# A change to a kernel

A Trainium2 kernel in raw Bass. Each change is traced through the code before it is run; then its result is given, and at the end why.

## The inputs

From the reference program:

~~~python
D_MODEL = 1024
BATCH = 1
SEQ = 256
DEPTH = 2
GRID_W = 64
CTX_LEN = 256
HEAD_DIM = 64
ROPE_THETA = 10000.0
EPS = 1e-6
NEG = -1e30
N_MOD = 6
A_HEADS = 8
A_KV_HEADS = 2
A_BLOCK = 128
A_WINDOW = 128
B_HEADS = 8
NA_ROWS = 8
NA_COLS = 16
C_HEADS = 4
C_DK = 128
C_DV = 256
C_GATE_RANK = 16
C_GATE_TAU = 16.0
C_CHUNK = 64
PEER_HEADS = 8
PEER_NKEYS = 128
PEER_EXPERTS = PEER_NKEYS * PEER_NKEYS
PEER_QDIM = 256
PEER_HALF = PEER_QDIM // 2
PEER_TOPK = 16
PEER_BLOCK = 128
A_Q = A_HEADS * HEAD_DIM
A_KV = A_KV_HEADS * HEAD_DIM
B_W = B_HEADS * HEAD_DIM
C_K = C_HEADS * C_DK
C_V = C_HEADS * C_DV
KV_SPLITS = (A_KV, A_KV, B_W, B_W, C_K, C_V, 2 * C_GATE_RANK)
Q_SPLITS = (A_Q, B_W, C_K, C_V, 3 * D_MODEL)
N_KV_COLS = sum(KV_SPLITS)
IN_WIDTH = N_KV_COLS + sum(Q_SPLITS)
kernel_name = 'hybrid_dit_parallel_mixers_peer'
_drawn_inputs = setup_inputs
def setup_inputs(seed: int = 0) -> dict:
    key = jax.random.key(seed)
    ks = iter(jax.random.split(key, 40))
    def nrm(shape, scale):
        return jax.random.normal(next(ks), shape, jnp.float32) * scale
    D, Ly = D_MODEL, DEPTH
    return {
        'x': nrm((BATCH, SEQ, D), 1.0),
        'c': nrm((BATCH, D), 1.0),
        'ctx': nrm((BATCH, CTX_LEN, D), 1.0),
        'c_ctx': nrm((D,), 1.0),
        'w_mod': nrm((Ly, D, N_MOD * D), 0.5 * D ** -0.5),
        'b_mod': nrm((Ly, N_MOD * D), 0.02),
        'norm1': 1.0 + nrm((Ly, D), 0.05),
        'norm2': 1.0 + nrm((Ly, D), 0.05),
        'w_in': nrm((Ly, D, IN_WIDTH), D ** -0.5),
        'qn_a': 1.0 + nrm((Ly, HEAD_DIM), 0.05),
        'kn_a': 1.0 + nrm((Ly, HEAD_DIM), 0.05),
        'sink_a': nrm((Ly, A_HEADS), 0.5),
        'qn_b': 1.0 + nrm((Ly, HEAD_DIM), 0.05),
        'kn_b': 1.0 + nrm((Ly, HEAD_DIM), 0.05),
        'rpb_b': nrm((Ly, B_HEADS, 2 * NA_ROWS - 1, 2 * NA_COLS - 1), 0.1),
        'wa2_f': nrm((Ly, C_GATE_RANK, C_K), C_GATE_RANK ** -0.5),
        'ba_f': nrm((Ly, C_K), 0.1),
        'wa2_b': nrm((Ly, C_GATE_RANK, C_K), C_GATE_RANK ** -0.5),
        'ba_b': nrm((Ly, C_K), 0.1),
        'gn_c': 1.0 + nrm((Ly, C_DV), 0.05),
        'w_oa': nrm((Ly, A_Q, D), A_Q ** -0.5),
        'w_ob': nrm((Ly, B_W, D), B_W ** -0.5),
        'w_oc': nrm((Ly, C_V, D), C_V ** -0.5),
        'w_out': nrm((Ly, D, D), D ** -0.5),
        'w_pq': nrm((Ly, D, PEER_HEADS * PEER_QDIM), D ** -0.5),
        'pq_g': 1.0 + nrm((Ly, PEER_HALF), 0.05),
        'sub_keys': nrm((Ly, PEER_HEADS, 2, PEER_NKEYS, PEER_HALF), PEER_HALF ** -0.5),
        'peer_u': nrm((Ly, PEER_EXPERTS, D), D ** -0.5),
        'peer_v': nrm((Ly, PEER_EXPERTS, D), 0.5),
    }
def setup_inputs(seed=0):
    import zlib
    import numpy as np
    out = dict(_drawn_inputs(seed))
    spreads = {}
    factors = {'qn_a': 8.0,
     'kn_a': 8.0,
     'sink_a': 8.0,
     'qn_b': 8.0,
     'kn_b': 8.0,
     'rpb_b': 25.275,
     'ba_f': 5.478,
     'ba_b': 5.874,
     'gn_c': 4.322}
    for name, (base, spread) in spreads.items():
        noise = np.random.default_rng([zlib.crc32(name.encode()), seed]).standard_normal(out[name].shape)
        drawn = base * np.exp(spread * noise) if base else spread * noise
        out[name] = jnp.asarray(drawn.astype(out[name].dtype))
    for name, factor in factors.items():
        out[name] = (out[name] * factor).astype(out[name].dtype)
    return out
~~~

## The kernel

This version passes the check below. Parts that the changes do not touch are left out, as marked.

~~~python
from contextlib import ExitStack
import numpy as np
import concourse.bass as bass
from concourse import mybir
FP = mybir.dt.float32
I32 = mybir.dt.int32
U32 = mybir.dt.uint32
ALU = mybir.AluOpType
ACT = mybir.ActivationFunctionType
AX = mybir.AxisListType
P = 128
D = 1024
# ... lines 13 to 15 left out
NT = (SEQ + CTX) // P
LT = SEQ // P
GRID_W, NA_COLS = 64, 16
HD = 64
NEG = -1e30
EPS = 1e-6
CDK, CDV, CH = 128, 256, 4
TAU = 16.0
E_KEYS, E_HEADS, TOPK = 128, 8, 16
NEXP = E_KEYS * E_KEYS
PK = E_HEADS * TOPK
RING = 3
SLOT = 4096
# ... lines 29 to 35 stand in the diff
O_KC, O_VC, O_AC = 1280, 1792, 2816
O_QA, O_QB, O_QC, O_RC, O_G = 2848, 3360, 3872, 4384, 5408
KINDS = ["mod", "norm1", "attnA", "attnB", "gla0", "gla1", "merge", "norm2", "pick", "expert"]
# ... lines 39 to 44 stand in the diff
    units = []
    def add(run, name, cols, groups, engine):
        units.append(dict(run=run, name=name, layer=RUNS[run][1], cols=cols, groups=groups, engine=engine))
    for r, (kind, l) in enumerate(RUNS):
        nq = q_tiles(l)
        if kind == "attnA":
            add(r, "w_in", (O_KA, 256), NT, "act")
            add(r, "w_in", (O_QA, 512), nq, "act")
        elif kind == "attnB":
            add(r, "w_in", (O_KB, 512), NT, "act")
            add(r, "w_in", (O_QB, 512), nq, "act")
            add(r, "w_in", (O_VB, 512), NT, "act")
        elif kind in ("gla0", "gla1"):
            hp = int(kind[-1])
            add(r, "w_in", (O_AC, 32), 2, "act")
            add(r, "w_in", (O_KC + 256 * hp, 256), 2, "act")
            add(r, "w_in", (O_QC + 256 * hp, 256), 2, "act")
            add(r, "w_in", (O_VC + 512 * hp, 512), NT, "act")
            add(r, "w_in", (O_RC + 512 * hp, 512), nq, "act")
        elif kind == "merge":
            for br, name in enumerate(("w_oa", "w_ob", "w_oc")):
                for quarter in range(4):
                    add(r, name, (256 * quarter, 256), 4, "mix")
                    units[-1]["gate_col"] = O_G + D * br + 256 * quarter
            for half in range(2):
                add(r, "w_out", (512 * half, 512), nq, "dve")
        elif kind == "pick":
            add(r, "sub_keys", (0, 0), 4, "dve")
            for n in range(4):
                add(r, "w_pq", (512 * n, 512), 4, "act")
        if (kind, l) in MOD_AT:
            layer, which = MOD_AT[kind, l]
            for n in which:
                add(r, "w_mod", (512 * n, 512), 2, "act")
# ... lines 79 to 81 left out
def count_groups():
    order, seen = [], {"act": 0, "dve": 0}
    for u in UNITS:
        u["first"] = len(order)
        for j in range(u["groups"]):
# ... lines 87 to 90 left out
    for n, u in enumerate(UNITS):
        u["free_after"] = u["first"] + u["groups"]
# ... lines 93 to 96 left out
RUN_UNITS = [[n for n, u in enumerate(UNITS) if u["run"] == r and u["name"] != "w_mod"] for r in range(len(RUNS))]
RUN_MODS = [[n for n, u in enumerate(UNITS) if u["run"] == r and u["name"] == "w_mod"] for r in range(len(RUNS))]
# ... lines 99 to 101 left out
def signals(r):
    kind, l = RUNS[r]
    nq = q_tiles(l)
    na = len(ATT_UNITS[l])
    if kind == "mod":
        return dict(mod_small=1 if l == 0 else 0, mod_cols=1, mod_sig=1, mod_act_in=1)
    if kind in ("norm1", "norm2"):
        n = NT if kind == "norm1" else nq
        back = 2 * n if kind == "norm2" else 0
        return dict(norm_sq=1, norm_var=1, norm_std=1, norm_x=n, norm_T=2 * n + back, norm_h=2 * n, norm_tok=back)
    if kind in ("attnA", "attnB"):
        nbias = 4 * LT if kind == "attnB" else 0
        return dict(bias_turned=nbias, bias_ready=nbias, prep_var=NT, prep_std=NT, prep_qk=NT, qk_T=NT + nq, qk_copied=NT + nq,
                    scores=na, score_max=na, probs=na, probs_T=na, probs_copied=na, heads_out=nq,
                    heads_normed=nq, heads_T=nq, heads_copied=nq)
    if kind in ("gla0", "gla1"):
        return dict(gla_z=4, gla_soft=4, gla_zfree=4, gla_ready=1,
                    gla_diff=2 + LEVELS, gla_exp=4 + LEVELS, gla_fac=4 + LEVELS, gla_sg=nq,
                    gla_kT=6, gla_kcopied=6, gla_upd=6, gla_state=6,
                    gla_att=LEVELS + 1, gla_attfree=LEVELS + 1,
                    gla_o=nq, gla_osq=nq, gla_ovar=nq, gla_ostd=nq, gla_oy=nq, gla_oT=nq, gla_ocopied=nq)
# ... lines 123 to 134 stand in the diff
    bases, now = [], {}
    for r in range(len(RUNS)):
        bases.append(dict(now))
        for name, n in signals(r).items():
            now[name] = now.get(name, 0) + n
    return bases, now
BASES, TOTALS = signal_bases()
def backbone(nc, t, out):
    ctx = ExitStack()
    with ctx:
        def sb(name, shape, dt=FP):
            return ctx.enter_context(nc.sbuf_tensor(name, shape, dt))
        x_sb = sb("x_sb", [P, NT, D])
        hT = sb("hT", [P, KC, NT * P])
# ... lines 149 to 154 left out
        iota = sb("iota", [P, TOPK])
# ... lines 156 to 177 left out
        bank = [ctx.enter_context(nc.psum_tensor(f"bank{i}", [P, 512], FP)) for i in range(8)]
        sems = {name: ctx.enter_context(nc.semaphore(name)) for name in TOTALS}
        for name in ("const_in", "phase_end", "group_done", "evac_act", "evac_dve", "dve_chain", "act_chain",
                     "stage_in", "slots_granted", "diags_granted", "out_done", "arena_in"):
            sems[name] = ctx.enter_context(nc.semaphore(name))
        ring_in = [ctx.enter_context(nc.semaphore(f"ring_in{i}")) for i in range(RING)]
        row_in = [ctx.enter_context(nc.semaphore(f"row_in{i}")) for i in range(GB)]
        S = sems
        class At:
            def __init__(self, r):
                self.base = BASES[r]
            def __call__(self, name, n):
                assert n >= 1
                return self.base.get(name, 0) + n
# ... lines 192 to 239 left out
        def arena_gla():
# ... lines 241 to 250 left out
            return dict(
# ... lines 252 to 270 left out
        def arena_merge():
            a = carve()
            return dict(y=a(KC * NT * P).rearrange("p (k t) -> p k t", k=KC),
# ... lines 274 to 277 left out
        def junk_and_diag(z):
            return dict(junk=z.rearrange("p (b d) -> p b d", b=2),
                        diag=z[:, 0:DB * P].rearrange("p (b t) -> p b t", b=DB))
        def arena_peer():
            a = carve()
            tok, idx, gval, rstd = a(NT * D), a(NT * PK), a(NT * PK), a(64)
            rows = a(GB * D)
            return dict(tok=tok.rearrange("p (t d) -> p t d", t=NT),
                        idx=idx.bitcast(I32).rearrange("p (t k) -> p t k", t=NT),
                        gval=gval.rearrange("p (t k) -> p t k", t=NT), rstd=rstd,
                        rows=rows.rearrange("p (b d) -> p b d", b=GB),
                        skT=rows[:, 0:2048].rearrange("p (g n) -> p g n", g=16),
                        qT=rows[:, 2048:3072].rearrange("p (b k) -> p b k", b=2),
                        q2T=rows[:, 3072:4096].rearrange("p (b k) -> p b k", b=2),
                        gdiag=rows[:, 4096:6144].rearrange("p (s d) -> p s d", s=2),
                        **junk_and_diag(a(2 * D)), acc=a(D),
                        dots=a(PK), gel=a(PK), coef=a(PK), gb=a(2 * D).rearrange("p (s d) -> p s d", s=2),
                        stage=a(16).bitcast(I32),
                        s=oT[:, :, :].rearrange("p c (g n) -> p (c g) n", n=P)
                        .rearrange("p (t g) n -> p t g n", t=NT),
                        hot=hT[:, 0:4, :].rearrange("p c (m j) -> p (c m) j", j=TOPK),
                        cand=hT[:, 4:8, :].rearrange("p c (h m) -> p (c h) m", h=2),
                        tv=a(PK), tp=a(PK).bitcast(U32), gs=a(8),
                        ie=a(2 * PK).rearrange("p (w k) -> p w k", w=2),
                        sv=a(256).rearrange("p (g k) -> p g k", g=16),
                        si=a(256).bitcast(U32).rearrange("p (g k) -> p g k", g=16),
                        k12=a(256).bitcast(U32).rearrange("p (w k) -> p w k", w=2),
                        k12f=a(256).rearrange("p (w k) -> p w k", w=2))
        block = ctx.enter_context(nc.Block())
        def arena_in_count(r):
            return sum({"attnA": 1, "attnB": 17, "gla0": 5, "gla1": 5}.get(kind, 0) for kind, _ in RUNS[:r + 1])
# ... lines 309 to 312 left out
        def _(sp):
            for name, dst in (("ident", ident[:, :]), ("turn", turn[:, :]), ("iota", iota[:, :]),
                              ("cos", cos[:, :, :]), ("sin", sin[:, :, :])):
                sp.dma_start(dst, t[name]).then_inc(S["const_in"], 16)
            for n in range(len(UNITS)):
# ... lines 318 to 328 left out
                if n == 0:
                    for i, (name, half) in enumerate((("x", 0), ("x", 1), ("ctx", 0), ("ctx", 1))):
                        sp.dma_start(x_sb[:, i, :], t[name][0][P * half:P * (half + 1), :])\
# ... lines 332 to 338 left out
        def _(pool):
            arena_loads = [0]
            for r, (kind, l) in enumerate(RUNS):
# ... lines 342 to 347 left out
                elif kind == "attnA":
                    pool.dma_start(arena_attn(0)["mask"], t["mask_a"]).then_inc(S["arena_in"], 16)
                elif kind == "attnB":
                    a = arena_attn(1)
                    pool.dma_start(a["mask"], t["mask_b"]).then_inc(S["arena_in"], 16)
                    for qr in range(SEQ // GRID_W):
                        for kr in range(SEQ // GRID_W):
                            src = bass.AP(t["rpb_b"].tensor, l * 8 * 465 + (7 + kr - qr) * 31 + NA_COLS - GRID_W,
# ... lines 356 to 359 left out
                elif kind in ("gla0", "gla1"):
# ... lines 361 to 365 left out
                    for d, name in enumerate(("wa2_f", "wa2_b")):
                        pool.dma_start(g["w2"][:, d, :], t[name][l][:, 256 * hp:256 * (hp + 1)])\
                            .then_inc(S["arena_in"], 16)
                elif kind == "expert":
                    e = arena_peer()
                    nq = q_tiles(l)
# ... lines 372 to 380 stand in the diff
                                pool.tensor_copy(e["stage"][:, 8 * half:8 * half + 8],
                                                 e["idx"][:, i, bass.ds(it * 16 + 8 * half, 8)])\
                                    .then_inc(S["ex_stage"], 1)
                                pool.wait_ge(S["ex_stage"], it * 2 + stage_n)
                                for s in range(GB):
                                    pool.wait_ge(S["ex_used"], it * 16 + (first + 1 + s))
                                    pool.sem_inc(S["slots_granted"], 1)
                                    pool.indirect_dma_start(
                                        out=e["rows"][:, s, :], out_offset=None, in_=table,
                                        in_offset=bass.IndirectOffsetOnAxis(
                                            ap=e["stage"][:, 8 * half + s:8 * half + s + 1], axis=0),
                                    ).then_inc(row_in[s], 16)
                pool.drain().then_inc(S["phase_end"], 1)
        @block.tensor
        def _(pe):
            def open_group(n, j):
                if j == 0:
                    pe.wait_ge(ring_in[n % RING], UNITS[n]["loaded"])
                g = UNITS[n]["first"] + j
                if g >= 4:
                    engine, count = GROUPS[g - 4]
                    pe.wait_ge(S["evac_" + engine], count)
                return group_bank(n, j)
            def tokens_major(n, w, tiles):
                sv = slot_view(n)
                for i in range(tiles):
                    b = open_group(n, i)
                    for k in range(KC):
                        m = nc.tensor.matmul(b[:, 0:w], hT[:, k, P * i:P * (i + 1)], sv[:, k, 0:w],
# ... lines 410 to 417 left out
            def mod_turn(n):
                pe.wait_ge(S["evac_act"], GROUPS[UNITS[n]["first"]][1])
# ... lines 420 to 424 left out
            def gate_rows(diag, at):
                pe.wait_ge(S["gate_diag"], at("gate_diag", 1))
                for s in range(2):
                    for half in range(2):
                        nc.tensor.matmul(bank[4 + 2 * s + half][:, :], ones[:, :],
                                         diag[:, s, 512 * half:512 * (half + 1)], start=True, stop=True)\
                            .then_inc(S["gate_b"], 1)
            def features_major(n, j, c0, w, src, tokens):
                sv = slot_view(n)
                b = open_group(n, j)
                for k in range(KC):
                    m = nc.tensor.matmul(b[0:w, 0:tokens], sv[:, k, c0:c0 + w], src[:, k, 0:tokens],
                                         start=(k == 0), stop=(k == KC - 1))
                return m
            for r, (kind, l) in enumerate(RUNS):
# ... lines 440 to 453 left out
                elif kind in ("norm1", "norm2"):
                    a = arena_norm()
                    n = NT if kind == "norm1" else nq
                    for i in range(n):
                        pe.wait_ge(S["norm_x"], at("norm_x", i + 1))
                        for half in range(2):
# ... lines 460 to 479 left out
                elif kind in ("attnA", "attnB"):
# ... lines 481 to 511 left out
                    def scores(u):
                        i, h = ATT_UNITS[l][u]
                        half, qc = (h // 4, h % 4) if br == 0 else (h % 2, h // 2)
                        kch = 0 if br == 0 else qc
                        lo = 0 if i < LT else SEQ
                        rows = slice(HD * half, HD * (half + 1))
# ... lines 518 to 562 left out
                elif kind in ("gla0", "gla1"):
# ... lines 564 to 569 left out
                    for d in range(2):
                        pe.wait_ge(S["evac_act"], GROUPS[UNITS[ua]["first"] + 1][1])
# ... lines 572 to 594 left out
                    for n, (d, s) in enumerate(steps):
# ... lines 596 to 599 left out
                        if n == 0:
                            pe.wait_ge(S["evac_act"], GROUPS[UNITS[uv]["first"] + NT - 1][1])
# ... lines 602 to 651 left out
                elif kind == "merge":
# ... lines 653 to 667 left out
                    pe.wait_ge(S["evac_dve"], GROUPS[UNITS[n_last]["first"] + 3][1])
                    for n in u:
                        sv = slot_view(n)
# ... lines 671 to 676 left out
                elif kind == "pick":
                    a = arena_peer()
                    us, upq = units[0], units[1:]
                    sv = slot_view(us)
# ... lines 681 to 686 left out
                    def score(gr):
                        n, j = upq[gr // 4], gr % 4
                        pe.wait_ge(S["evac_act"], GROUPS[UNITS[n]["first"] + j][1])
                        if gr == 0:
                            pe.wait_ge(S["evac_dve"], GROUPS[UNITS[us]["first"] + 3][1])
                            pe.wait_ge(S["gate_copied"], at("gate_copied", 4))
                        if gr >= 3:
                            pe.wait_ge(S["pk_scopied"], at("pk_scopied", gr - 2))
# ... lines 695 to 701 left out
                        last.then_inc(S["pk_score"], 1)
# ... lines 703 to 708 left out
                elif kind == "expert":
                    e = arena_peer()
                    if l == 0:
                        pe.sem_inc(S["ex_sums"], DB)
                    used0 = BASES[r].get("ex_used", 0)
                    for i in range(nq):
# ... lines 715 to 717 left out
                        with pe.Fori(0, PK // 16) as it:
                            for n in range(16):
                                s = n % GB
                                pe.wait_ge(row_in[s], it * 32 + 16 * (used0 // GB + (2 * i + 1) * (PK // GB) + n // GB + 1))
                                pe.wait_ge(S["ex_diag"], it * 16 + at("ex_diag", i * PK + n + 1))
# ... lines 723 to 732 left out
        def _(act):
            chain = [0]
            def link(ins):
                chain[0] += 1
                ins.then_inc(S["act_chain"], 1)
                act.wait_ge(S["act_chain"], chain[0])
            def wait_group(n, j):
                act.wait_ge(S["group_done"], UNITS[n]["first"] + j + 1)
# ... lines 741 to 768 left out
            for r, (kind, l) in enumerate(RUNS):
# ... lines 770 to 782 left out
                elif kind in ("norm1", "norm2"):
# ... lines 784 to 792 left out
                    nc.scalar.activation(small[:, 8:8 + n], small[:, 4:4 + n], ACT.Sqrt).then_inc(S["norm_std"], 1)
# ... lines 794 to 798 left out
                elif kind in ("attnA", "attnB"):
# ... lines 800 to 815 left out
                    for i in range(NT):
                        act.wait_ge(S["prep_var"], at("prep_var", i + 1))
                        nh = (kw + (512 if i < nq else 0)) // HD
                        nc.scalar.activation(a["ss"][:, i, 0:nh], a["ss"][:, i, 0:nh], ACT.Sqrt).then_inc(S["prep_std"], 1)
# ... lines 820 to 859 left out
                elif kind in ("gla0", "gla1"):
# ... lines 861 to 911 left out
                    for lv in range(LEVELS):
                        act.wait_ge(S["gla_diff"], at("gla_diff", 3 + lv))
                        eq, ek = g["E"][lv % 2]
                        nc.scalar.activation(eq[:, 0:nq, :, :], eq[:, 0:nq, :, :], ACT.Exp, scale=sc)
                        nc.scalar.activation(ek[:, 0:nq, :, :], ek[:, 0:nq, :, :], ACT.Exp, scale=sc)\
# ... lines 917 to 932 left out
                    for i in range(nq):
                        act.wait_ge(S["gla_ovar"], at("gla_ovar", i + 1))
                        nc.scalar.activation(g["ss"][:, 8 + 2 * i:10 + 2 * i], g["ss"][:, 8 + 2 * i:10 + 2 * i],
                                             ACT.Sqrt).then_inc(S["gla_ostd"], 1)
# ... lines 937 to 944 left out
                elif kind == "merge":
# ... lines 946 to 948 left out
                    for q, n in enumerate(u):
# ... lines 950 to 952 left out
                        for c in range(2):
                            b = wait_group(n, 2 * c)
                            if m >= 2:
                                act.wait_ge(S["evac_dve"], GROUPS[UNITS[u[(m - 2) // 2]]["first"] + 2 * ((m - 2) % 2) + 1][1])
# ... lines 957 to 959 left out
                elif kind == "pick":
                    a = arena_peer()
                    if l + 1 < DEPTH:
                        small_loads(l + 1)
                    gate_diag(a["gdiag"], 5)
                    for gr in range(16):
                        b = wait_group(units[1 + gr // 4], gr % 4)
                        if gr >= 2:
# ... lines 968 to 981 stand in the diff
                        with act.Fori(0, PK // 16) as it:
                            for n in range(16):
                                act.wait_ge(S["ex_sums"], it * 16 + at("ex_sums", i * PK + n + 1))
                                act.sem_inc(S["diags_granted"], 1)
# ... lines 986 to 995 stand in the diff
            for z, val, _ in rows:
                last = v.max(val[:, 0:8], z)
            link(last)
            for z, val, place in rows:
                v.max_index(place[:, 0:8], val[:, 0:8], z)
            for z, val, _ in rows:
                last = v.match_replace(z, val[:, 0:8], z, -3.0e38)
            link(last)
            for z, val, _ in rows:
                last = v.max(val[:, 8:16], z)
            link(last)
            for z, val, place in rows:
                last = v.max_index(place[:, 8:16], val[:, 8:16], z)
            link(last)
        @block.vector
        def _(dve):
            chain = [0]
            v = nc.vector
            def link(ins):
                chain[0] += 1
                ins.then_inc(S["dve_chain"], 1)
                dve.wait_ge(S["dve_chain"], chain[0])
            def signal(ins, name, at, n):
                ins.then_inc(S[name], 1)
                dve.wait_ge(S[name], at(name, n))
            def wait_group(n, j):
                dve.wait_ge(S["group_done"], UNITS[n]["first"] + j + 1)
                return group_bank(n, j)
            def evac_count(n, j):
                return GROUPS[UNITS[n]["first"] + j][1]
            def mod_finish(k0, k1):
                last = v.tensor_tensor(mod_col[:, k0:k1, :, :].rearrange("p i k s -> p (i k) s"),
                                       mod_raw[:, KC * k0:KC * k1, :],
                                       par_col[:, 48 + KC * k0:48 + KC * k1].unsqueeze(2)
                                       .broadcast_to([P, KC * (k1 - k0), 2]), ALU.add)
                link(last)
                w = 0 if k0 == 0 else 1
# ... lines 1033 to 1077 stand in the diff
                nq_tok = nq * P
                units = RUN_UNITS[r]
                meet_before(dve, r)
                if kind == "mod":
                    m = arena_mod()
                    dve.wait_ge(S["mod_sig"], at("mod_sig", 1))
                    v.tensor_copy(par_col[:, :], bank[4][:, 0:96])
                    v.tensor_tensor(c_col[:, :, :], bank[4][:, 32:48].rearrange("p (s k) -> p s k", s=2),
                                    m["sig"].rearrange("p (s k) -> p s k", s=2), ALU.mult)\
# ... lines 1087 to 1092 left out
                elif kind in ("norm1", "norm2"):
# ... lines 1094 to 1097 left out
                    v.tensor_scalar(small[:, 4:4 + n], small[:, 0:n], 1.0 / D, EPS, ALU.mult, ALU.add)\
                        .then_inc(S["norm_var"], 1)
                    dve.wait_ge(S["norm_std"], at("norm_std", 1))
                    link(v.reciprocal(small[:, 12:12 + n], small[:, 8:8 + n]))
                    def normalise(i):
                        if i >= 2:
                            dve.wait_ge(S["norm_T"], at("norm_T", 2 * i - 2))
                        v.tensor_scalar(a["xn"][:, i % 2, :], x_sb[:, i, :], small[:, 12 + i:13 + i], None, ALU.mult)\
                            .then_inc(S["norm_x"], 1)
                    normalise(0)
                    for i in range(n):
# ... lines 1109 to 1111 left out
                        for half in range(2):
                            j = 2 * i + half
                            dve.wait_ge(S["norm_T"], at("norm_T", j + 1))
                            for c in range(4):
                                k = 4 * half + c
                                last = v.tensor_scalar(hT[:, k, P * i:P * (i + 1)],
                                                       bank[4 + j % 4][:, P * c:P * (c + 1)],
                                                       scale_col[:, w, k, s:s + 1], mod_col[:, 3 * w, k, s:s + 1],
                                                       ALU.mult, ALU.add)
                            last.then_inc(S["norm_h"], 1)
                elif kind in ("attnA", "attnB"):
# ... lines 1123 to 1125 left out
                    for i in range(NT):
                        w = kw + (512 if i < nq else 0)
                        nh = w // HD
# ... lines 1129 to 1132 left out
                        link(v.tensor_tensor(a["tmp"][:, 0:w], a["qk"][:, i, 0:w], a["qk"][:, i, 0:w], ALU.mult))
                        link(v.tensor_reduce(a["ss"][:, i, 0:nh], a["tmp"][:, 0:w].rearrange("p (h d) -> p h d", d=HD),
                                             AX.X, ALU.add))
                        v.tensor_scalar(a["ss"][:, i, 0:nh], a["ss"][:, i, 0:nh], 1.0 / HD, EPS, ALU.mult, ALU.add)\
# ... lines 1137 to 1145 left out
                    for i in range(NT):
                        w = kw + (512 if i < nq else 0)
                        nh = w // HD
# ... lines 1149 to 1204 left out
                elif kind in ("gla0", "gla1"):
# ... lines 1206 to 1222 left out
                        last = v.tensor_tensor_scan(g["P"][d], g["reset"], g["P"][d], 0.0, ALU.mult, ALU.add)
# ... lines 1224 to 1259 left out
                            last = v.tensor_copy(g["S"][d][:, 0, :, :], b[:, :].rearrange("p (h v) -> p h v", h=2))
# ... lines 1261 to 1263 left out
                                last = v.scalar_tensor_tensor(out=g["S"][d][:, s, hh, :], in0=g["S"][d][:, s - 1, hh, :],
                                                              scalar=g["dec"][:, d, i, hh:hh + 1],
                                                              in1=b[:, CDV * hh:CDV * (hh + 1)],
                                                              op0=ALU.mult, op1=ALU.add)
# ... lines 1268 to 1293 left out
                    for i in range(nq):
                        dve.wait_ge(S["gla_osq"], at("gla_osq", i + 1))
                        v.tensor_scalar(g["ss"][:, 8 + 2 * i:10 + 2 * i], g["ss"][:, 2 * i:2 * i + 2], 1.0 / CDV, EPS,
                                        ALU.mult, ALU.add).then_inc(S["gla_ovar"], 1)
                    for i in range(nq):
                        dve.wait_ge(S["gla_ostd"], at("gla_ostd", i + 1))
                        link(v.reciprocal(g["ss"][:, 2 * i:2 * i + 2], g["ss"][:, 8 + 2 * i:10 + 2 * i]))
# ... lines 1301 to 1303 left out
                        for hh in range(2):
                            last = v.scalar_tensor_tensor(out=y[:, CDV * hh:CDV * (hh + 1)],
                                                          in0=bank[4 + i][:, CDV * hh:CDV * (hh + 1)],
                                                          scalar=g["ss"][:, 2 * i + hh:2 * i + hh + 1], in1=gn[:, :],
                                                          op0=ALU.mult, op1=ALU.mult)
                        link(last)
                        link(v.tensor_tensor(y, y, g["r"][:, i, :], ALU.mult))
                        dve.wait_ge(S["gla_sg"], at("gla_sg", i + 1))
                        v.tensor_tensor(y, y, g["sg"][:, i % 2, :], ALU.mult).then_inc(S["gla_oy"], 1)
                elif kind == "merge":
# ... lines 1314 to 1317 left out
                    for q, n in enumerate(gates):
                        for c in range(2):
# ... lines 1320 to 1323 left out
                            if q < 4:
                                v.tensor_tensor(y, b[:, 0:nq_tok], sg, ALU.mult).then_inc(S["evac_dve"], 1)
                            else:
                                link(v.tensor_tensor(tmp, b[:, 0:nq_tok], sg, ALU.mult))
                                v.tensor_tensor(y, y, tmp, ALU.add).then_inc(S["evac_dve"], 1)
# ... lines 1329 to 1334 left out
                    for half, n in enumerate(units[-2:]):
                        cols = slice(512 * half, 512 * (half + 1))
                        for i in range(nq):
                            b = wait_group(n, i)
                            tmp = a["tmp"][:, i % 2, :]
                            link(v.tensor_tensor(tmp, b[:, :], a["gb"][:, 0 if i < LT else 1, cols], ALU.mult))
                            v.tensor_tensor(x_sb[:, i, cols], x_sb[:, i, cols], tmp, ALU.add).then_inc(S["evac_dve"], 1)
                elif kind == "pick":
                    a = arena_peer()
                    for j in range(4):
                        b = wait_group(units[0], j)
                        v.tensor_scalar(a["skT"][:, 4 * j:4 * j + 4, :], b[:, :].rearrange("p (g n) -> p g n", g=4),
                                        par_col[:, 24:25], None, ALU.mult).then_inc(S["evac_dve"], 1)
                    for s in range(4):
                        dve.wait_ge(S["gate_b"], at("gate_b", s + 1))
                        v.tensor_copy(a["gb"][:, s // 2, 512 * (s % 2):512 * (s % 2) + 512], bank[4 + s][:, :])\
                            .then_inc(S["gate_copied"], 1)
                    for gr in range(16):
                        dve.wait_ge(S["pk_score"], at("pk_score", gr + 1))
# ... lines 1354 to 1369 stand in the diff
                        for n in range(GB):
                            v.memset(e["acc"][:, P * n:P * (n + 1)], 0.0).then_inc(S["ex_used"], 1)
                    used0 = BASES[r].get("ex_used", 0)
                    rows0 = used0 // GB
                    for i in range(nq):
                        for table in range(2):
# ... lines 1376 to 1383 stand in the diff
                                                     ALU.mult))
# ... lines 1385 to 1391 stand in the diff
                                        dve.wait_ge(S["ex_used"], it * 16 + (used0 + GB + ps * PK + n))
                                        if table == 0:
                                            dve.wait_ge(row_in[s], it * 32 + 16 * (rows0 + ps * (PK // GB) + n // GB + 1))
                                            v.scalar_tensor_tensor(
                                                out=e["junk"][:, n % 2, :], in0=e["rows"][:, s, :], scalar=1.0,
                                                in1=e["tok"][:, i, :], op0=ALU.mult, op1=ALU.mult,
                                                accum_out=e["dots"][:, bass.ds(it * 16 + n, 1)]).then_inc(S["ex_used"], 1)
                                        else:
                                            dve.wait_ge(S["ex_sums"], it * 16 + at("ex_sums", DB + i * PK + n + 1))
                                            v.scalar_tensor_tensor(
# ... lines 1402 to 1409 stand in the diff
                        v.tensor_tensor(e["acc"][:, 0:HALF], bank[i % 2][:, :], gate[:, 0:HALF], ALU.mult)
                        link(v.tensor_tensor(e["acc"][:, HALF:D], e["acc"][:, HALF:D], gate[:, HALF:D], ALU.mult))
                        link(v.tensor_tensor(x_sb[:, i, :], x_sb[:, i, :], e["acc"], ALU.add))
                dve.drain().then_inc(S["phase_end"], 1)
def shape_constants():
    pos = np.arange(SEQ)
# ... lines 1416 to 1418 left out
    ang = np.concatenate([row * inv, row * inv, col * inv, col * inv], axis=-1).astype(np.float32)
# ... lines 1420 to 1435 left out
    return dict(ident=np.eye(P, dtype=np.float32), turn=turn, cos=tiles(np.cos(ang)), sin=tiles(np.sin(ang) * sign),
                mask_a=tiles(mask_a), mask_b=tiles(mask_b), lvl=lvl, diag2=2.0 * np.eye(P, dtype=np.float32),
                reset=reset.reshape(P, -1),
                iota=np.tile(np.arange(TOPK, dtype=np.float32), (P, 1)))
# ... lines 1440 to 1454 left out
~~~

## The check

Each version is built for the chip and then run in the instruction-level simulator with its race detector on. The run must end, and the outputs must be finite and agree with the reference within bounds. A version can fail by a data race, a semaphore race, a deadlock, NaN or inf, wrong values, a read of memory that it has not written, or a refusal by the build. The simulator fills memory that was never written with NaN and refuses most reads of bytes that still belong to an earlier tile.

## Change 1, to the kernel above

~~~diff
--- before.py
+++ after.py
@@ -29,7 +29,6 @@
 LEVELS = 7
 GB = 8
 DB = 4
-STRETCHES = [((0, 2), (2, 4), (4, 6), (6, 8)), ((0, 1), (1, 2), (2, 3), (3, 5), (5, 6), (6, 8))]
 HALF = D // 2
 PADW = P + 1
 O_KA, O_VA, O_KB, O_VB = 0, 128, 256, 768
@@ -39,6 +38,15 @@
 RUNS = [(kind, l) for l in range(DEPTH) for kind in KINDS]
 MOD_AT = {("mod", 0): (0, range(0, 4)), ("gla0", 0): (0, range(4, 12)), ("gla1", 0): (1, range(0, 4)),
           ("gla0", 1): (1, range(4, 12))}
+def stretches(i, table, nq):
+    ahead = (i + 1, 0, 0) if i + 1 < nq else None
+    if table == 0:
+        if i == 0:
+            return [(k, k + 1, (0, 1, k)) for k in range(4)] + [(4, 8, ahead)]
+        return [(0, 8, ahead)]
+    if ahead is None:
+        return [(0, 8, None)]
+    return [(k - 1, k, (i + 1, k // 4, k % 4)) for k in range(1, 8)] + [(7, 8, None)]
 def q_tiles(l):
     return NT if l < DEPTH - 1 else LT
 def weight_units():
@@ -123,12 +131,12 @@
     if kind == "merge":
         return dict(mod_rest=1, gate_diag=1, gate_b=4, gate_copied=4)
     if kind == "pick":
-        return dict(pk_score=16, pk_scopied=16, pk_var=1, pk_std=1, pk_top=1, pk_exp=1, pk_idx=1,
+        return dict(pk_score=16, pk_scopied=16, pk_var=2, pk_std=2, pk_top=1, pk_idx=1,
                     gate_diag=1, gate_b=4, gate_copied=4)
     if kind == "expert":
         return dict(ex_gelu=nq, ex_stage=nq * 2 * PK // GB,
                     ex_used=nq * 2 * PK,
-                    pk_top=nq - 1, pk_exp=nq - 1, pk_idx=nq - 1,
+                    pk_top=2 * nq - 1, pk_exp=nq, pk_idx=2 * nq - 1,
                     ex_coef=nq, ex_diag=nq * PK, ex_sums=nq * PK, ex_total=nq)
     return {}
 def signal_bases():
@@ -372,9 +380,10 @@
                     tables = [t[name].rearrange("l e d -> (l e) d") for name in ("peer_u", "peer_v")]
                     passes = [(i, table) for i in range(nq) for table in tables]
                     for ps, (i, table) in enumerate(passes):
-                        if ps % 2 == 0 and i >= 1:
-                            pool.wait_ge(S["pk_idx"], at("pk_idx", i))
-                        with pool.Fori(0, PK // 16) as it:
+                      for hh in range(2):
+                        if ps % 2 == 0 and (i, hh) != (0, 0):
+                            pool.wait_ge(S["pk_idx"], at("pk_idx", 2 * i + hh))
+                        with pool.Fori(4 * hh, 4 * hh + 4) as it:
                             for half in range(2):
                                 first = BASES[r].get("ex_used", 0) + ps * PK + 8 * half
                                 stage_n = BASES[r].get("ex_stage", 0) + ps * 16 + half + 1
@@ -968,14 +977,16 @@
                             act.wait_ge(S["pk_score"], at("pk_score", gr - 1))
                         nc.scalar.activation(a["q2T"][:, gr % 2, 0:nq * P], b[:, 0:nq * P], ACT.Square)
                         nc.scalar.copy(a["qT"][:, gr % 2, 0:nq * P], b[:, 0:nq * P]).then_inc(S["evac_act"], 1)
-                    act.wait_ge(S["pk_var"], at("pk_var", 1))
-                    rstd = a["rstd"].rearrange("p (g t) -> p g t", t=NT)[:, :, 0:nq]
-                    nc.scalar.activation(rstd, rstd, ACT.Sqrt).then_inc(S["pk_std"], 1)
-                    act.wait_ge(S["pk_top"], at("pk_top", 1))
-                    nc.scalar.activation(a["gval"][:, 0, :], a["gval"][:, 0, :], ACT.Exp).then_inc(S["pk_exp"], 1)
+                        if gr in (9, 15):
+                            half = gr // 15
+                            act.wait_ge(S["pk_var"], at("pk_var", half + 1))
+                            rstd = a["rstd"].rearrange("p (g t) -> p g t", t=NT)[:, 8 * half:8 * half + 8, 0:nq]
+                            nc.scalar.activation(rstd, rstd, ACT.Sqrt).then_inc(S["pk_std"], 1)
                 elif kind == "expert":
                     e = arena_peer()
                     for i in range(nq):
+                        act.wait_ge(S["pk_top"], at("pk_top", 2 * i + 1))
+                        nc.scalar.activation(e["gval"][:, i, :], e["gval"][:, i, :], ACT.Exp).then_inc(S["pk_exp"], 1)
                         act.wait_ge(S["ex_used"], at("ex_used", GB + (2 * i + 1) * PK))
                         nc.scalar.activation(e["gel"], e["dots"], ACT.Gelu).then_inc(S["ex_gelu"], 1)
                         act.wait_ge(S["ex_coef"], at("ex_coef", i + 1))
@@ -986,10 +997,6 @@
                                 nc.scalar.activation(e["diag"][:, n % DB, :], ident[:, :], ACT.Identity,
                                                      scale=e["coef"][:, bass.ds(it * 16 + n, 1)])\
                                     .then_inc(S["ex_diag"], 1)
-                        if i + 1 < nq:
-                            act.wait_ge(S["pk_top"], at("pk_top", i + 1))
-                            nc.scalar.activation(e["gval"][:, i + 1, :], e["gval"][:, i + 1, :], ACT.Exp)\
-                                .then_inc(S["pk_exp"], 1)
                 act.drain().then_inc(S["phase_end"], 1)
         def top16(rows, link):
             v = nc.vector
@@ -1033,45 +1040,57 @@
                 return v.scalar_tensor_tensor(out=scale_col[:, w, :, :], in0=mod_col[:, 3 * w + 1, :, :], scalar=1.0,
                                               in1=par_col[:, 8 * w:8 * w + 8].unsqueeze(2).broadcast_to([P, KC, 2]),
                                               op0=ALU.add, op1=ALU.mult)
-            def choose(i, part, l, at, n):
+            def choose(i, half, step, l, at, n):
                 a = arena_peer()
-                s, sv, si, tv, tp = a["s"][:, i, :, :], a["sv"], a["si"], a["tv"], a["tp"]
+                nh = E_HEADS // 2
+                heads, groups = slice(nh * half, nh * half + nh), slice(2 * nh * half, 2 * nh * half + 2 * nh)
+                picks = slice(TOPK * nh * half, TOPK * nh * (half + 1))
+                s, sv, si = a["s"][:, i, :, :], a["sv"][:, groups, :], a["si"][:, groups, :]
+                tv, tp = a["tv"], a["tp"]
                 lists = sv.rearrange("p (h w) k -> p h w k", w=2)
-                tv3 = tv.rearrange("p (h k) -> p h k", h=E_HEADS)
-                g3 = a["gval"][:, i, :].rearrange("p (h k) -> p h k", h=E_HEADS)
-                if part < 3:
-                    top16([(s[:, gr, :], sv[:, gr, :], si[:, gr, :]) for gr in range(6 * part, min(6 * part + 6, 16))],
-                          link)
-                if part == 2:
+                if step == 0:
+                    top16([(s[:, gr, :], a["sv"][:, gr, :], a["si"][:, gr, :])
+                           for gr in range(groups.start, groups.stop)], link)
+                elif step == 1:
                     rstd = a["rstd"].rearrange("p (g t) -> p g t", t=NT)
-                    link(v.tensor_tensor(sv, sv, rstd[:, :, i:i + 1].broadcast_to([P, 16, TOPK]), ALU.mult))
-                    c4 = a["cand"].rearrange("p h (j k) -> p h j k", k=TOPK)
-                    link(v.tensor_tensor(c4, lists[:, :, 0, :].unsqueeze(3).broadcast_to([P, E_HEADS, TOPK, TOPK]),
-                                         lists[:, :, 1, :].unsqueeze(2).broadcast_to([P, E_HEADS, TOPK, TOPK]),
+                    link(v.tensor_tensor(sv, sv, rstd[:, groups, i:i + 1].broadcast_to([P, 2 * nh, TOPK]), ALU.mult))
+                    c4 = a["cand"][:, heads, :].rearrange("p h (j k) -> p h j k", k=TOPK)
+                    link(v.tensor_tensor(c4, lists[:, :, 0, :].unsqueeze(3).broadcast_to([P, nh, TOPK, TOPK]),
+                                         lists[:, :, 1, :].unsqueeze(2).broadcast_to([P, nh, TOPK, TOPK]),
                                          ALU.add))
-                elif part in (3, 4):
                     top16([(a["cand"][:, h, :], tv[:, TOPK * h:TOPK * (h + 1)], tp[:, TOPK * h:TOPK * (h + 1)])
-                           for h in range(4 * (part - 3), 4 * (part - 2))], link)
-                elif part == 5:
-                    v.tensor_tensor(g3, tv3, tv3[:, :, 0:1].broadcast_to([P, E_HEADS, TOPK]), ALU.subtract)\
+                           for h in range(heads.start, heads.stop)], link)
+                elif step == 2:
+                    tv3 = tv[:, picks].rearrange("p (h k) -> p h k", h=nh)
+                    g3 = a["gval"][:, i, picks].rearrange("p (h k) -> p h k", h=nh)
+                    v.tensor_tensor(g3, tv3, tv3[:, :, 0:1].broadcast_to([P, nh, TOPK]), ALU.subtract)\
                         .then_inc(S["pk_top"], 1)
-                    v.tensor_scalar(a["k12"][:, 0, :], tp, 4, None, ALU.logical_shift_right)
-                    v.tensor_scalar(a["k12"][:, 1, :], tp, TOPK - 1, None, ALU.bitwise_and)
+                    v.tensor_scalar(a["k12"][:, 0, picks], tp[:, picks], 4, None, ALU.logical_shift_right)
+                    v.tensor_scalar(a["k12"][:, 1, picks], tp[:, picks], TOPK - 1, None, ALU.bitwise_and)
                     link(v.tensor_copy(sv, si))
-                    link(v.tensor_copy(a["k12f"], a["k12"]))
-                elif part in (6, 7):
-                    w = part - 6
-                    link(v.tensor_tensor(a["hot"], a["k12f"][:, w, :].unsqueeze(2).broadcast_to([P, PK, TOPK]),
-                                         iota[:, :].unsqueeze(1).broadcast_to([P, PK, TOPK]), ALU.is_equal))
-                    h4 = a["hot"].rearrange("p (h k) j -> p h k j", h=E_HEADS)
+                    link(v.tensor_copy(a["k12f"][:, :, picks], a["k12"][:, :, picks]))
+                if step >= 2:
+                    w = step - 2
+                    hot = a["hot"][:, picks, :]
+                    link(v.tensor_tensor(hot, a["k12f"][:, w, picks].unsqueeze(2).broadcast_to([P, nh * TOPK, TOPK]),
+                                         iota[:, :].unsqueeze(1).broadcast_to([P, nh * TOPK, TOPK]), ALU.is_equal))
+                    h4 = hot.rearrange("p (h k) j -> p h k j", h=nh)
                     link(v.tensor_tensor(h4, h4, lists[:, :, w, :].unsqueeze(2)
-                                         .broadcast_to([P, E_HEADS, TOPK, TOPK]), ALU.mult))
-                    link(v.tensor_reduce(a["ie"][:, w, :], a["hot"], AX.X, ALU.add))
-                if part == 7:
-                    link(v.scalar_tensor_tensor(out=a["ie"][:, 0, :], in0=a["ie"][:, 0, :], scalar=float(E_KEYS),
-                                                in1=a["ie"][:, 1, :], op0=ALU.mult, op1=ALU.add))
-                    signal(v.tensor_scalar(a["idx"][:, i, :], a["ie"][:, 0, :], float(l * NEXP), None, ALU.add),
+                                         .broadcast_to([P, nh, TOPK, TOPK]), ALU.mult))
+                    link(v.tensor_reduce(a["ie"][:, w, picks], hot, AX.X, ALU.add))
+                if step == 3:
+                    link(v.scalar_tensor_tensor(out=a["ie"][:, 0, picks], in0=a["ie"][:, 0, picks],
+                                                scalar=float(E_KEYS), in1=a["ie"][:, 1, picks],
+                                                op0=ALU.mult, op1=ALU.add))
+                    signal(v.tensor_scalar(a["idx"][:, i, picks], a["ie"][:, 0, picks], float(l * NEXP), None, ALU.add),
                            "pk_idx", at, n)
+            def query_norms(half, nq, at):
+                a = arena_peer()
+                rstd = a["rstd"].rearrange("p (g t) -> p g t", t=NT)[:, 8 * half:8 * half + 8, 0:nq]
+                v.tensor_scalar(rstd, bank[7][:, 8 * nq * half:8 * nq * (half + 1)].rearrange("p (g t) -> p g t", t=nq),
+                                1.0 / P, EPS, ALU.mult, ALU.add).then_inc(S["pk_var"], 1)
+                dve.wait_ge(S["pk_std"], at("pk_std", half + 1))
+                link(v.reciprocal(rstd, rstd))
             for r, (kind, l) in enumerate(RUNS):
                 at = At(r)
                 nq = q_tiles(l)
@@ -1354,16 +1373,13 @@
                         signal(v.tensor_copy(a["s"][:, 0:nq, gr, :],
                                              bank[4 + gr % 3][:, 0:nq_tok].rearrange("p (t n) -> p t n", t=nq)),
                                "pk_scopied", at, gr + 1)
-                        if gr in (5, 11):
-                            choose(0, gr // 6, l, at, 1)
-                    v.tensor_scalar(a["rstd"].rearrange("p (g t) -> p g t", t=NT)[:, :, 0:nq],
-                                    bank[7][:, 0:16 * nq].rearrange("p (g t) -> p g t", t=nq), 1.0 / P, EPS,
-                                    ALU.mult, ALU.add).then_inc(S["pk_var"], 1)
-                    dve.wait_ge(S["pk_std"], at("pk_std", 1))
-                    rstd = a["rstd"].rearrange("p (g t) -> p g t", t=NT)[:, :, 0:nq]
-                    link(v.reciprocal(rstd, rstd))
-                    for part in range(2, 8):
-                        choose(0, part, l, at, 1)
+                        if gr == 7:
+                            choose(0, 0, 0, l, at, 1)
+                        elif gr == 9:
+                            query_norms(0, nq, at)
+                        elif gr in (10, 11, 12):
+                            choose(0, 0, gr - 9, l, at, 1)
+                    query_norms(1, nq, at)
                 elif kind == "expert":
                     e = arena_peer()
                     if l == 0:
@@ -1376,8 +1392,7 @@
                             ps = 2 * i + table
                             if table == 1:
                                 g3 = e["gval"][:, i, :].rearrange("p (h k) -> p h k", h=E_HEADS)
-                                if i >= 1:
-                                    dve.wait_ge(S["pk_exp"], at("pk_exp", i))
+                                dve.wait_ge(S["pk_exp"], at("pk_exp", i + 1))
                                 link(v.tensor_reduce(e["gs"], g3, AX.X, ALU.add))
                                 link(v.reciprocal(e["gs"], e["gs"]))
                                 link(v.tensor_tensor(g3, g3, e["gs"].unsqueeze(2).broadcast_to([P, E_HEADS, TOPK]),
@@ -1385,7 +1400,7 @@
                                 dve.wait_ge(S["ex_gelu"], at("ex_gelu", i + 1))
                                 v.tensor_tensor(e["coef"], e["gel"], e["gval"][:, i, :], ALU.mult)
                                 signal(v.memset(e["acc"], 0.0), "ex_coef", at, i + 1)
-                            for part, (it0, it1) in enumerate(STRETCHES[table]):
+                            for it0, it1, choice in stretches(i, table, nq):
                                 with dve.Fori(it0, it1) as it:
                                     for n in range(16):
                                         s = n % GB
@@ -1402,8 +1417,9 @@
                                                 out=e["acc"][:, HALF:D], in0=e["rows"][:, s, HALF:D],
                                                 scalar=e["coef"][:, bass.ds(it * 16 + n, 1)],
                                                 in1=e["acc"][:, HALF:D], op0=ALU.mult, op1=ALU.add).then_inc(S["ex_used"], 1)
-                                if it1 < PK // 16 and i + 1 < nq:
-                                    choose(i + 1, 3 * table + part, l, at, i + 1)
+                                if choice is not None:
+                                    tile, half, step = choice
+                                    choose(tile, half, step, l, at, 2 * tile + half)
                         dve.wait_ge(S["ex_used"], used0 + GB + (2 * i + 2) * PK)
                         dve.wait_ge(S["ex_total"], at("ex_total", i + 1))
                         gate = e["gb"][:, 0 if i < LT else 1, :]
~~~

### Trace

1. The diff in order.
 - `STRETCHES` becomes `stretches(i, table, nq)`, giving DVE loop ranges and an optional `(tile, half, step)`.
 - `signals`: pick has `pk_var=2, pk_std=2, pk_top=1, pk_idx=1` and no `pk_exp`; expert has `pk_top=2*nq-1, pk_exp=nq, pk_idx=2*nq-1`.
 - Pool expert: each pass is split by `hh` into its 0..3 and 4..7, with a `pk_idx` wait on table 0.
 - ACT pick: the Sqrt is split and sits inside the loop at gr 9 and 15 (`rstd`). ACT expert: Exp on `gval[:, i, :]` moves to the top of tile i.
 - DVE `choose` works per half and step (`s`, `sv`, `si`, `cand`, `tv`, `tp`, `gval`, `k12`, `k12f`, `hot`, `ie`, `idx`). `query_norms` reads bank 7 and writes `rstd`.
 - DVE pick: `choose(0, 0, 0)` at gr 7, `query_norms(0)` at gr 9, steps 1, 2, 3 at gr 10, 11, 12, and `query_norms(1)` after the loop.
 - DVE expert: an unconditional `pk_exp` wait, and the new stretch loop.

2. `pk_idx` counts. Pick signals once, `at("pk_idx", 1)`. In expert, `choose(tile, half, ...)` passes n = 2*tile + half. Tile 0 half 1 gives 1, tile 1 gives 2 and 3, and the last for nq = 4 is 7 = 2*4-1. For nq = 2 it is 3. Pool waits `at("pk_idx", 2*i + hh)` except at (0, 0): 1, then 2, 3, up to 7. These agree. Tile 0 half 0 needs no wait if the run boundary orders pick before expert; `phase_end` exists, and its wait lines are left out.

3. `pk_top` and `pk_exp`. Expert `pk_top` goes 1 (tile 0 half 1), 2, 3, ..., 7. ACT waits `at("pk_top", 2*i+1)`: 1, 3, 5, 7, each meaning both halves of tile i. `pk_exp` is raised once per tile and DVE waits i+1. These agree.

4. Does the stretch order deadlock? Tile 0 table 0: DVE runs it = 0, 1, 2, 3 with `choose(0,1,0..3)` after each, so `pk_idx` 1 arrives before the stretch (4, 8). Pool needs it only before it = 4. Then comes `choose(1,0,0)`. Table 1 of tile 0: k = 1..7 gives (1,0,1), (1,0,2), (1,0,3), (1,1,0) ... (1,1,3), with stretches (0,1)...(6,7), then (7,8). A middle tile has table 0 = (0,8) then `(i+1,0,0)`. The last tile has no choice on either table. ACT reaches its wait for tile i+1 only after all diagonals of tile i, so DVE's table 1 stretches are fed meanwhile. No cycle appears.

5. Pool loop values: `it * 2 + stage_n`, `it * 16 + first + 1 + s` and the index `it * 16 + 8 * half` use absolute `it`, and `Fori(4, 8)` keeps it absolute. At it = 4 the picks start at 64 = TOPK*4, the first pick of head 4. The split matches `picks`.

6. Shapes in `choose`. Half 0: groups 0..7, heads 0..3, picks 0..63. `lists` from `sv` [P, 8, 16] is [P, 4, 2, 16]. `cand[:, 0:4, :]` is [P, 4, 256], as c4 [P, 4, 16, 16]. `hot[:, 0:64, :]` as h4 is [P, 4, 16, 16]. `g3` and `tv3` are [P, 4, 16]. All consistent; step 2 copies `si` to `sv` only after step 1 used the scores.

7. Bank 7. DVE at gr 9 reads columns 0..8*nq-1 after `pk_score` 10. Can PE be writing group 10's sums into that bank? `score(10)` waits for `evac_act` of group 10. ACT evacuates group 10 only after its gr 9 body, which waits `pk_var` 1, raised by that very read. The Trainium skill ("PSUM — Partial Sum Buffer") treats two engines in one bank and quadrant as a collision even at disjoint columns, and this chain keeps them apart. The second read follows `pk_score` 16. That suspicion closes. ACT at gr 9 waits on DVE, which needs `score(9)` and thus evac 9, issued earlier by ACT: no deadlock.

8. Where does step 1 at gr 10 write? `cand=hT[:, 4:8, :]`, and `hot=hT[:, 0:4, :]`. For half 0, `cand` heads 0..3 occupy 4*256 = 1024 floats, i.e. hT chunks 4 and 5. `hot` picks 0..63 are 64*16 = 1024 floats, chunks 0 and 1. Before the change these writes (parts 2 and up) came after all 16 trips, that is after `pk_score` 16. In-loop parts 0 and 1 only ran `top16` on `s`, which lies in `oT`.

9. Who still reads hT at gr 10? Pick has four `w_pq` units of four groups each. ACT evacuates them as `b[:, 0:nq * P]`, features on partitions and tokens on columns, the layout `features_major(n, j, c0, w, src, tokens)` makes with `src[:, k, 0:tokens]` over all KC chunks. norm2 writes the normalised, modulated activations into `hT` feature-major in `hT[:, k, P*i:P*(i+1)]`; `tok` is token-major. The issuing lines 703 to 708 are left out, but the only feature-major input printed is hT, so every projection 0..15 reads chunks 0, 1, 4 and 5.

10. Is projection 15 ordered before DVE's write? DVE at gr 10 has only waited `pk_score` 11 (`score(10)` done). Projection 15 opens its bank with `evac_act` of group 11, since `open_group` waits for `GROUPS[g - 4]`. DVE has no wait on `group_done` for groups 11..15 in this loop. Only PE issuing projection 15 ahead of `score(10)` would order it, a lookahead of five groups. With the ordinary lookahead of one or two, projections 13, 14 and 15 follow `score(10)` in PE order. `score(14)` waits `pk_scopied` 12, which DVE raises only after its gr 10 choice, so a projection placed behind it is even forced to see changed hT. Nothing printed makes the late projections' reads of hT precede `cand`.

11. Middle and late writes: step 2 at gr 11 writes `hot` chunks 0, 1 after `pk_score` 12, and step 3 at gr 12 again after 13. The same question meets the same absence of a wait. In layer 1, nq = 2 reads columns 0..255 of each chunk, and c4 fills columns 0..511 of chunks 4 and 5, so the overlap stays.

12. Expert: PE's printed lines there use rows and diagonals, so `hot` and `cand` writes have no printed reader to meet. `gval` halves are written by DVE before `pk_top`, then Exp, then `pk_exp`.

13. Weighing: counts, shapes, bank 7 and loop order hold. The fault is DVE writing `cand` and `hot` over hT while later query projections still read it, with no semaphore between them. Bad query values would follow too, but the race detector would meet the unordered accesses first, already in layer 0's pick. The left-out PE order is the remaining doubt. The forecast is a data race.

Verdict before the run: it fails with a data race (chance of passing: 7 in 100).

### Result

The version failed with a data race.

~~~text
RaceCondition: Single-core race (core 0)
WRITE(hT) without proper synchronization with prior op READ(hT) which is PE instruction #2066, but this WRITE is only synchronized with PE instructions through #2061.
Prior Instruction I-6527 :  PE Matmult out=[dt.float32@bank0_set:[[512, 128], [1, 512]]] in=[dt.float32@hT_set+2048:[[4096, 128], [1, 512]], dt.float32@ring_set+6144:[[12288, 128], [1, 128]]] start_tensor_calc=False stop_tensor_calc=False tile_size=(128, 128) tile_position=(0, 0) 
Current Instruction I-13481 : DVE TensorTensor wait:S[dve_chain]>=180 out=[dt.float32@hT_set+2048:[[4096, 128], [1, 1024]]] in=[dt.float32@arena_set+19416:[[20480, 128], [32, 4], [1, 16], [0, 16]], dt.float32@arena_set+19432:[[20480, 128], [32, 4], [0, 16], [1, 16]]] op=AluOpType.add  update:S[dve_chain]++1
  Fi
~~~

## Trying a fix

Step 10 found it. The `DVE TensorTensor` at `hT_set+2048` is the first `cand` write, chunk 4; PE #2066 reads that chunk for a later projection, beyond #2061. DVE must wait for projection 15's `group_done` before any half 0 write to hT.

~~~diff
--- before.py
+++ after.py
@@ -1379,4 +1379,5 @@
                             query_norms(0, nq, at)
                         elif gr in (10, 11, 12):
+                            wait_group(units[-1], 3)
                             choose(0, 0, gr - 9, l, at, 1)
                     query_norms(1, nq, at)
~~~

The wait puts all `cand` and `hot` writes behind the last projection. The risk is deadlock: `score(14)` needs `pk_scopied` 12, and DVE has raised only 11. #2066 is the fifth matmul after #2061 and uses bank 0, which likely makes it projection 12 right after `score(10)`. Projection 15 then likely precedes `score(14)`, and `score(13)` needs only 11. A pass is likely, unless an expert-phase fault was hidden. Chance of passing: 86 in 100.

The patched version passed the check.

The pass confirms that waiting for the last projection's `group_done` removes the race and does not deadlock in either layer; it was not run on a chip. The forecast guessed the left-out PE order. The pass shows that projection 15 is issued before `score(14)`, because `score(14)` needs `pk_scopied` 12, which DVE raises only after the new wait. This cures the fault but gives up overlap: steps 1 to 3 no longer run beside unfinished projections. Scratch in `rows` from column 6144, which no printed pick view uses, could hold the half 0 `cand` and `hot` of the pick phase instead. It would not serve in the expert phase, where gathers fill `rows`. It rests on the left-out lines using those columns for nothing else.

## Why change 1 failed

The code lacks a wait that the rule requires: a buffer that another engine reads may be overwritten only after that engine's last read of its old contents is known to be done. The Trainium skill says engines run in parallel and order only through semaphores. Before the change, everything that writes `cand` and `hot` ran after all 16 scores, and so after the projections that feed them.

On a chip, projections could read candidates in place of activations, so harm is possible (not run).

The trace in hindsight. Steps 8 to 10 decided it. Step 9 inferred the feature-major source from the evacuation shape, and step 10 assumed a lookahead of one or two groups, because PE's issuing lines are left out; the message settles that at least one projection read lies beyond what DVE had waited for. Step 11's `hot` writes at gr 11 and 12 were not reported, but they have the same hazard, and the patched version puts the same wait before them. The counts, shapes and bank 7 chain of steps 2 to 7 are consistent with its pass, since the patch changes none of those lines.

To carry over. When work is moved from after a loop into it, resolve every scratch view it writes to its backing tensor, and check that the other engines' earlier accesses to those bytes are covered by the waits in force at the new position.
